# A change to a kernel

A Trainium2 kernel in raw Bass. Each change is traced through the code before it is run; then its result is given, and at the end why.

## The inputs

From the reference program:

~~~python
D_MODEL = 1024
BATCH = 1
SEQ = 1024
DEPTH = 2
EPS = 1e-5
ATTN_HEADS = 8
ATTN_KV_HEADS = 2
HEAD_DIM = 64
WINDOW = 128
ATTN_BLOCK = 128
ATTN_WIDTH = ATTN_HEADS * HEAD_DIM
KV_WIDTH = ATTN_KV_HEADS * HEAD_DIM
POOL_WINDOWS = (2, 4, 8, 16)
POOL_GROUPS = 4
POOL_WIDTH = D_MODEL // 2
POOL_GROUP_DIM = POOL_WIDTH // POOL_GROUPS
AP_IN = ATTN_WIDTH + 2 * KV_WIDTH + POOL_WIDTH
AP_OUT = ATTN_WIDTH + POOL_WIDTH
SSD_INNER = 2 * D_MODEL
SSD_HEAD_DIM = 64
SSD_HEADS = SSD_INNER // SSD_HEAD_DIM
SSD_GROUPS = 4
SSD_STATE = 128
SSD_CONV = 4
SSD_CHUNK = 128
SSD_CONV_DIM = SSD_INNER + 2 * SSD_GROUPS * SSD_STATE
SSD_IN = 2 * SSD_INNER + 2 * SSD_GROUPS * SSD_STATE + SSD_HEADS
FFN_HIDDEN = -(-8 * D_MODEL // (3 * 256)) * 256
N_EVEN = (DEPTH + 1) // 2
N_ODD = DEPTH // 2
kernel_name = "hybrid_swa_sink_pool_ssd_trunk"
_drawn_inputs = setup_inputs
def setup_inputs(seed: int = 0) -> dict:
    key = jax.random.key(seed)
    ks = jax.random.split(key, 24)
    f32 = jnp.float32
    def nrm(k, shape, scale):
        return jax.random.normal(k, shape, f32) * scale
    x = jax.random.normal(ks[0], (BATCH, SEQ, D_MODEL), f32)
    mix_norm_w = 1.0 + nrm(ks[1], (DEPTH, D_MODEL), 0.1)
    ap_w_in = nrm(ks[2], (N_EVEN, D_MODEL, AP_IN), D_MODEL ** -0.5)
    ap_sinks = nrm(ks[3], (N_EVEN, ATTN_HEADS), 0.5)
    pool_w = nrm(ks[4], (N_EVEN, POOL_GROUPS, POOL_GROUP_DIM, POOL_GROUP_DIM), POOL_GROUP_DIM ** -0.5)
    pool_scale = 1.0 + nrm(ks[5], (N_EVEN, POOL_WIDTH), 0.1)
    ap_w_out = nrm(ks[6], (N_EVEN, AP_OUT, D_MODEL), AP_OUT ** -0.5)
    ssd_w_in = nrm(ks[7], (N_ODD, D_MODEL, SSD_IN), D_MODEL ** -0.5)
    ssd_conv_w = nrm(ks[8], (N_ODD, SSD_CONV, SSD_CONV_DIM), SSD_CONV ** -0.5)
    ssd_conv_b = nrm(ks[9], (N_ODD, SSD_CONV_DIM), 0.02)
    dt0 = jnp.exp(jax.random.uniform(ks[10], (N_ODD, SSD_HEADS), f32, math.log(1e-3), math.log(1e-1)))
    ssd_dt_bias = dt0 + jnp.log(-jnp.expm1(-dt0))
    ssd_A_log = jnp.log(jax.random.uniform(ks[11], (N_ODD, SSD_HEADS), f32, 1.0, 16.0))
    ssd_D = 1.0 + nrm(ks[12], (N_ODD, SSD_HEADS), 0.1)
    ssd_norm_w = 1.0 + nrm(ks[13], (N_ODD, SSD_INNER), 0.1)
    ssd_w_out = nrm(ks[14], (N_ODD, SSD_INNER, D_MODEL), SSD_INNER ** -0.5)
    ffn_norm_w = 1.0 + nrm(ks[15], (DEPTH, D_MODEL), 0.1)
    w_gate = nrm(ks[16], (DEPTH, D_MODEL, FFN_HIDDEN), D_MODEL ** -0.5)
    w_up = nrm(ks[17], (DEPTH, D_MODEL, FFN_HIDDEN), D_MODEL ** -0.5)
    w_down = nrm(ks[18], (DEPTH, FFN_HIDDEN, D_MODEL), FFN_HIDDEN ** -0.5)
    final_norm_w = 1.0 + nrm(ks[19], (D_MODEL,), 0.1)
    return {"x": x, "mix_norm_w": mix_norm_w, "ap_w_in": ap_w_in, "ap_sinks": ap_sinks,
            "pool_w": pool_w, "pool_scale": pool_scale, "ap_w_out": ap_w_out,
            "ssd_w_in": ssd_w_in, "ssd_conv_w": ssd_conv_w, "ssd_conv_b": ssd_conv_b,
            "ssd_dt_bias": ssd_dt_bias, "ssd_A_log": ssd_A_log, "ssd_D": ssd_D,
            "ssd_norm_w": ssd_norm_w, "ssd_w_out": ssd_w_out, "ffn_norm_w": ffn_norm_w,
            "w_gate": w_gate, "w_up": w_up, "w_down": w_down, "final_norm_w": final_norm_w}
def setup_inputs(seed=0):
    import zlib
    import numpy as np
    out = dict(_drawn_inputs(seed))
    spreads = {}
    factors = {'ap_sinks': 8.0, 'ssd_conv_b': 2.99}
    for name, (base, spread) in spreads.items():
        noise = np.random.default_rng([zlib.crc32(name.encode()), seed]).standard_normal(out[name].shape)
        drawn = base * np.exp(spread * noise) if base else spread * noise
        out[name] = __import__('jax').numpy.asarray(drawn.astype(out[name].dtype))
    for name, factor in factors.items():
        out[name] = (out[name] * factor).astype(out[name].dtype)
    return out
~~~

## The kernel

This version passes the check below. Parts that the changes do not touch are left out, as marked.

~~~python
from contextlib import ExitStack
import concourse.bass as bass
from concourse import mybir
F32 = mybir.dt.float32
F32R = mybir.dt.float32r
ALU = mybir.AluOpType
ACT = mybir.ActivationFunctionType
AX_X = mybir.AxisListType.X
P = 128
EPS = 1e-5
NEG = -1e30
WINDOWS = (2, 4, 8, 16)
# ... lines 13 to 16 left out
LEAD = 4
# ... lines 18 to 22 left out
    def count(self, name, more=0):
        v = self.n[name] + more
        return v if self.i is None or not self.per.get(name) else self.i * self.per[name] + v
    def add(self, name, k=1):
        self.n[name] += k
# ... lines 28 to 35 left out
class Order:
    def __init__(self, names):
        self.at = {name: i + 1 for i, name in enumerate(names)}
        assert len(self.at) == len(names)
        self.total, self.seen = len(names), 0
    def count(self, layer, *name):
        return layer * self.total + self.at[name]
    def step(self, layer, *name):
        self.seen += 1
        assert self.seen == self.count(layer, *name), (self.seen, layer, name)
FIRST_PAIR = ("M1g", "M2g", "M1u", "M2u", "M3g", "M5g", "M6g", "M7g", "M5u", "M6u", "M4g", "M3u", "M7u")
TILE_ORDER = (0, 1, 2, 4, 3, 5, 6, 7)
NEXT_PAIR = ("M2g", "M5g", "M6g", "M3g", "M7g", "M1u", "M4g", "M2u", "M5u", "M6u", "M3u", "M7u")
def trunk(nc, x, mix_norm_w, ap_w_in, ap_sinks, pool_w, pool_scale, ap_w_out, ssd_w_in, ssd_conv_w,
          ssd_conv_b, ssd_dt_bias, ssd_A_log, ssd_D, ssd_norm_w, ssd_w_out, ffn_norm_w, w_gate, w_up,
          w_down, final_norm_w, out):
    S, DM = x.shape[1], x.shape[2]
    NT = S // P
# ... lines 54 to 83 left out
    with ExitStack() as ctx:
# ... lines 85 to 120 left out
        ps = ctx.enter_context(nc.psum_tensor("ps", [P, 8, BANK], F32))
# ... lines 122 to 248 left out
        class Piece:
            def __init__(self, n, i=None, per=0, turns=1):
                self.n, self.i, self.per = n, i, per
                all_ = [n + t * per for t in range(turns)]
                self.slot, self.raw = seq[n]
                assert all(seq[m] == seq[n] for m in all_)
                def back(m, which):
                    return next((d for d in range(1, m + 1) if seq[m - d][which] == seq[m][which]), None)
                def least(which):
                    got = [back(m, which) for m in all_]
                    return None if got[0] is None else min(got)
                self.slot_back, self.raw_back = least(0), least(1)
                def parts(m):
                    return sum(2 if k in halves else 1 for k in range(m + 1) if seq[k][1] == self.raw)
                self.parts = parts(n)
                self.parts_per = parts(n + per) - parts(n) if turns > 1 else 0
            def count(self, more=0):
                return self.n + more if self.i is None else self.i * self.per + (self.n + more)
            def raw_count(self):
                return 16 * self.parts if self.i is None else self.i * (16 * self.parts_per) + 16 * self.parts
        def pairs_of(first, nexts):
            return [(0, n) for n in first] + [(p + s, n) for p in range(1, NP) for s, n in nexts if p + s < NP]
        product_order = Order(pairs_of(FIRST_PAIR, [(0, "M1g"), (-1, "M4u")] + [(0, n) for n in NEXT_PAIR])
                              + [(NP - 1, "M4u")])
        hi_order = Order([(0, n) for n in ("M1g", "M2g", "M5g", "M1u", "M2u", "M3g", "M6g", "M7g", "M4g", "M5u",
                                           "M6u", "M3u", "M7u")]
                         + [(1, "M1g"), (0, "M4u")] + [(1, n) for n in ("M2g", "M5g", "M6g", "M3g", "M7g")]
                         + [(p + s, n) for p in range(1, NP)
                            for s, n in ((0, "M1u"), (0, "M4g"), (0, "M2u"), (0, "M5u"), (0, "M6u"), (0, "M3u"),
                                         (0, "M7u"), (1, "M1g"), (0, "M4u"), (1, "M2g"), (1, "M5g"), (1, "M6g"),
                                         (1, "M3g"), (1, "M7g")) if p + s < NP])
        lo_order = Order([(0, n) for n in ("M1g", "M2g", "M5g", "M1u", "M2u", "M3g", "M6g", "M7g", "M4g",
                                           "M5u", "M6u", "M3u", "M7u")]
                         + [(1, "M1g"), (0, "M4u")] + [(1, n) for n in ("M2g", "M5g", "M6g", "M3g", "M7g")]
                         + [(p + s, n) for p in range(1, NP)
                            for s, n in ((0, "M1u"), (0, "M4g"), (0, "M2u"), (0, "M5u"), (0, "M6u"), (0, "M3u"),
                                         (0, "M7u"), (1, "M1g"), (0, "M4u"), (1, "M2g"), (1, "M5g"), (1, "M6g"),
                                         (1, "M3g"), (1, "M7g")) if p + s < NP])
        sum_order = Order([(p, m, n) for p in range(NP) for m in "gu" for n in (5, 6, 3, 7)])
        copy_order = Order([(0, n) for n in ("M1g", "M1u", "M5g", "M6g", "M5u", "M6u")]
                           + [(p, n) for p in range(1, NP) for n in ("M1g", "M5g", "M6g", "M1u", "M5u", "M6u")])
        c_order = Order([(0, n) for n in ("11g", "11u", "half12g", "12g", "22g", "12u", "22u")]
                        + [(p, n) for p in range(1, NP) for n in ("11g", "12g", "22g", "11u", "12u", "22u")])
        silu_order = Order([(p, n) for p in range(NP) for n in ("11", "12", "22", "21")])
        h_order = Order([(p, n) for p in range(NP) for n in ("11", "12", "22", "21", "S1", "S2", "S4", "S3")])
        comb_val_order = Order([(n, i) for i in range(4) for n in ("T1", "T2", "T3", "T4")])
# ... lines 295 to 304 stand in the diff
        ADDS_TO = {"M1": ((4, 0), (4, 1), (0, 0), (0, 1)), "M2": ((4, 0),), "M5": ((4, 1), (0, 1)),
                   "M6": ((4, 1), (0, 0), (0, 1)), "M4": ((0, 0),), "M7": ((0, 0), (0, 1)), "M3": ((4, 1),)}
        add_order = Order([(n, t_, first, half) for n in DOWN for t_ in range(4) for first, half in ADDS_TO[n]])
        DOWN_ADDS = ("M5", "M6", "M4", "M7")
        d_order = Order([(j, p) for j, n in enumerate(DOWN) if n in DOWN_ADDS for p in range(NP)])
        SLICES = len(DOWN) * NP
        DMAS = {"M1": 2, "M2": 2, "M5": 3, "M6": 2, "M4": 1, "M7": 2, "M3": 1}
        def slice_dmas(j, p):
            return DMAS[DOWN[j]] + (DOWN[j] == "M4" and p == NP - 1)
# ... lines 314 to 328 left out
        def down_count(layer, j, p, t_=3):
# ... lines 330 to 345 left out
        cat_hi_done, cat_done = sem("cat_hi_done"), sem("cat_done")
# ... lines 347 to 350 left out
        v_full, po_full, po_added = sem("v_full"), sem("po_full"), sem("po_added")
        parked = [sem("parked0"), sem("parked1")]
        turn_full, t1_split = sem("turn_full"), sem("t1_split")
        comb_val_ready, comb_hi_done, comb_lo_done = sem("comb_val_ready"), sem("comb_hi_done"), sem("comb_lo_done")
# ... lines 355 to 385 left out
        def in_group(g):
            if isinstance(g, int):
                return lambda k: Piece(SSD0 + g * GP + k)
            return lambda k: Piece(SSD0 + k, g, GP, G - 1)
        block = ctx.enter_context(nc.Block())
        @block.sync
        def _(sp):
            def load(piece, *srcs):
# ... lines 394 to 400 left out
                elif len(srcs) == 2:
# ... lines 402 to 428 left out
            for n, s in enumerate(srcs):
                load(Piece(n), *s)
# ... lines 431 to 437 left out
            def ffn(layer):
# ... lines 439 to 459 left out
                def load_slice(j, p):
# ... lines 461 to 464 left out
                    elif s >= RING:
# ... lines 466 to 473 left out
                    elif n == "M2":
                        load_d(d21[p] if p < NP - 1 else d_val[i][:, :], 1, 0)
                    elif n == "M5":
                        load_d(d12[p], 0, 1)
                        load_d(d_val[i][:, :], 0, 0)
                    elif n == "M6":
                        load_d(d22[p], 1, 1)
                    elif n == "M4" and p == NP - 1:
                        load_d(d_val[i][:, :], 1, 0)
                    elif n == "M7":
# ... lines 484 to 487 left out
                parts = {5: (0, 2), 10: (2, 4), 11: (4, 6), 12: (6, 7)}
                back = {6: 0, 8: 1, 9: 2, 14: 4, 15: 5, 17: 6, 19: 7, 21: 3}
                for s in range(5, SLICES):
                    load_slice(s // NP, s % NP)
                    if s in parts:
                        for b in range(*parts[s]):
# ... lines 494 to 505 left out
            rows = ssd_w_out[0].rearrange("(j p) n -> p j n", p=P)
            def ssd_group(g):
# ... lines 508 to 515 left out
                for k in range(GP):
                    if k < NCB + BG:
                        load(piece(k), blocks[:, :, bass.ds(firsts[k], 1), :].rearrange("p k j c -> p k (j c)"))
                    else:
                        b = k - NCB - BG
                        load(piece(k), rows[:, bass.ds(g * BG + b, 1), :].rearrange("p j n -> p (j n)"))
# ... lines 522 to 539 left out
        def _(pool):
# ... lines 541 to 558 left out
                                   base=0, pattern=[[-1, P]], channel_multiplier=1).then_inc(masks_ready, 1)
            def lo(piece):
                pool.wait_ge(hi_done, piece.count(1))
                pool.tensor_tensor(w_lo[piece.slot][:, :], raw[piece.raw][:, :], f(w_hi[piece.slot][:, :]),
                                   ALU.subtract).then_inc(lo_done, 1)
            for n in range(10 + LEAD):
                lo(Piece(n))
            for j in range(2 * NT):
                pool.wait_ge(rsum_ready, j + 1)
                pr = prob[j % 3]
# ... lines 569 to 577 stand in the diff
                def p_lo_of(p, mn):
                    m, n = mn[2], int(mn[1])
                    pool.wait_ge(p_hi_done, hi_order.count(layer, p, mn))
                    v = wv[m]
                    src = {1: v[:, 0:H2, 0:P], 2: v[:, H2:, 0:P], 4: v[:, H2:, P:]}.get(n, p_val[n][:, :, :])
                    pool.tensor_tensor(p_lo[n][:, :, :], src, f(p_hi[n][:, :, :]), ALU.subtract).then_inc(p_lo_done, 1)
                    lo_order.step(layer, p, mn)
                def w_sum(p, m, n):
                    v = wv[m]
                    a11, a12, a21, a22 = v[:, 0:H2, 0:P], v[:, H2:, 0:P], v[:, 0:H2, P:], v[:, H2:, P:]
# ... lines 588 to 591 left out
                    elif p:
                        pool.wait_ge(product_full, product_order.count(layer, p - 1, f"M{n}u"))
                    elif n == 5 and layer == 0:
                        pool.wait_ge(po_full, 2 * NT)
                    elif n == 5:
# ... lines 597 to 607 left out
                def tail_lo3(i):
                    cols = slice(BANK + i * P, BANK + (i + 1) * P)
                    pool.wait_ge(comb_hi_done, comb_hi_order.count(layer, "T3", i))
# ... lines 611 to 620 left out
                p_lo_of(0, "M1u")
                p_lo_of(0, "M2u")
                p_lo_of(0, "M3g")
# ... lines 624 to 639 left out
                for p in range(1, NP + 1):
# ... lines 641 to 643 left out
                    if p < NP:
                        p_lo_of(p, "M2g")
                        sums_and_lo(p, "g")
                        p_lo_of(p, "M1u")
# ... lines 648 to 660 left out
            def ssd_group(g):
                piece = in_group(g)
                for k in range(NCB + 3):
                    lo(piece(k))
                for c in range(NT):
# ... lines 666 to 677 left out
                    for k in LO_AFTER_CHUNK.get(c, ()):
                        lo(piece(k))
# ... lines 680 to 699 left out
        def _(act):
# ... lines 701 to 704 left out
            t = Tally(unit=0, out=0, tile=0, chunk=0, loaded=0, conv=0, z=0, tail=0, group=0, ssq=0, xhi=0)
            def hi(piece, free=None, count=None):
                if free is not None:
                    act.wait_ge(free, count)
                act.wait_ge(raw_ready[piece.raw], piece.raw_count())
                act.activation(w_hi[piece.slot][:, :], raw[piece.raw][:, :], ACT.Copy).then_inc(hi_done, 1)
# ... lines 711 to 716 left out
            def norm(wait_tile, beside, tail):
                unit0 = t.n["unit"]
                def xhi(tt):
                    if tt < tail:
                        act.wait_ge(pair_full, unit0 + tt + 1)
                        src = pair(unit0 + tt)
                    else:
                        act.wait_ge(tail_full, t.count("tail", 1))
                        src = tail_pair(tt)
                        t.add("tail")
                    act.activation(xn_hi[:, :, tt * P:(tt + 1) * P], src.rearrange("p a (b c) -> p (a b) c", c=P), ACT.Copy)\
                        .then_inc(xn_hi_done, 1)
                for tt in range(NT):
                    if tt >= 3:
                        xhi(tt - 3)
                    wait_tile(tt)
                    square(tt, junk[:, :])
                    if tt in beside:
                        hi(beside[tt])
                for tt in range(NT - 3, NT):
                    xhi(tt)
                t.add("unit", tail)
                t.add("xhi", NT)
            act.wait_ge(masks_ready, PAD + 12)
            norm(lambda tt: act.wait_ge(x_loaded[tt], 16), {1: Piece(0), 3: Piece(1), 5: Piece(2), 7: Piece(3)},
                 tail=NT // 2)
            for k in range(10):
                t.add("unit", 2 if k == 7 else 1)
                hi(Piece(k + LEAD), pair_full, t.count("unit"))
# ... lines 746 to 751 left out
            NJ = 2 * NT
# ... lines 753 to 761 left out
            def v_hi(n):
                act.wait_ge(v_full, n + 1)
                act.activation(xn_hi[:, 0:QH, n * P:(n + 1) * P],
                               ps[:, 6, :].rearrange("p (h q) -> p h q", q=P), ACT.Copy).then_inc(cat_hi_done, 1)
            def pT_copy(j):
                act.wait_ge(t_full, j + 1)
                act.activation(probT[j % 2][:, :, :, :].rearrange("p a b c -> p (a b c)"),
                               flat(pT_banks(j)), ACT.Copy).then_inc(pT_ready, 1)
            exps(0, range(QH))
            exps(1, range(QH))
# ... lines 772 to 792 stand in the diff
                    if m == "u":
                        act.wait_ge(product_full, product_order.count(layer, p, f"M{n}g"))
                    elif p:
                        act.wait_ge(product_full, product_order.count(layer, p - 1, f"M{n}u"))
                    elif n not in (1, 2, 5):
                        act.wait_ge(out_full, 2 * NT * (1 + layer * G))
                    v = wv[m]
                    if n in (1, 2, 4):
                        act.wait_ge(wv_loaded[m], 16 * (layer * NP + p + 1))
                        src = {1: v[:, 0:H2, 0:P], 2: v[:, H2:, 0:P], 4: v[:, H2:, P:]}[n]
                    else:
                        act.wait_ge(sum_ready, sum_order.count(layer, p, m, n))
                        src = p_val[n][:, :, :]
                    act.activation(p_hi[n][:, :, :], src, ACT.Copy).then_inc(p_hi_done, 1)
                    hi_order.step(layer, p, mn)
                o, n_norm = t.n["out"], 1 + 2 * layer
                def split(ins, *name):
                    ins.then_inc(comb_hi_done, 1)
                    comb_hi_order.step(layer, *name)
                def xhi(tt):
                    q, cols = TILE_ORDER.index(tt), slice(tt * P, (tt + 1) * P)
                    banks = turn_banks(layer, q)
                    act.wait_ge(turn_full, NT * layer + q + 1)
                    act.activation(xn_hi[:, :, cols], banks.rearrange("p a (b c) -> p (a b) c", c=P), ACT.Copy)\
                        .then_inc(xn_hi_done, 1)
                    t.add("xhi")
                    lo_k, hi_k = (banks[:, r, :].rearrange("p (k c) -> p k c", c=P) for r in range(2))
                    split(act.activation(comb_val[:, :, cols], lo_k, ACT.Copy), "B11", tt)
                    split(act.activation(t4_val[:, :, cols], hi_k, ACT.Copy), "B21", tt)
                def tail_first(i):
# ... lines 823 to 825 left out
                    split(act.activation(comb_val[:, :, cols], lo_k, ACT.Copy), "B12", i)
                    split(act.activation(xn_hi[:, H2:, cols], hi_k, ACT.Copy), "B22", i)
                def tail_hi1(i):
                    cols = slice(BANK + i * P, BANK + (i + 1) * P)
                    act.wait_ge(comb_val_ready, comb_val_order.count(layer, "T1", i))
                    split(act.activation(xn_hi[:, 0:H2, cols], t1_val[:, :, cols], ACT.Copy), "T1", i)
                def tail_hi2(i):
                    cols = slice(i * P, (i + 1) * P)
                    act.wait_ge(comb_val_ready, comb_val_order.count(layer, "T2", i))
                    split(act.activation(comb_hi[:, :, cols], comb_val[:, :, cols], ACT.Copy), "T2", i)
                def tail_hi3(i):
                    cols = slice(BANK + i * P, BANK + (i + 1) * P)
                    act.wait_ge(comb_val_ready, comb_val_order.count(layer, "T3", i))
                    split(act.activation(comb_hi[:, :, cols], comb_val[:, :, cols], ACT.Copy), "T3", i)
                def tail_hi4(i):
                    cols = slice(i * P, (i + 1) * P)
                    act.wait_ge(comb_val_ready, comb_val_order.count(layer, "T4", i))
                    split(act.activation(t4_hi[:, :, cols], t4_val[:, :, cols], ACT.Copy), "T4", i)
                def park_and_square(q):
# ... lines 845 to 849 left out
                    elif layer:
# ... lines 851 to 855 left out
                for q in range(6):
                    if q >= 3:
                        xhi(TILE_ORDER[q - 3])
                    park_and_square(q)
                    if q == 2:
                        p_hi_of(0, "M1g")
                    if q == 3:
                        p_hi_of(0, "M2g")
                    if q == 4:
# ... lines 865 to 886 stand in the diff
                    bank, blk = {1: (bank_a(layer, m), "11"), 5: (bank_m5(p, m), "22"),
                                 6: (bank_a(layer, m), "12")}[n]
                    act.wait_ge(product_full, product_order.count(layer, p, mn))
                    if p:
                        act.wait_ge(h_ready, h_order.count(layer, p - 1, blk))
                    elif mn == "M1g":
                        for i in range(2):
                            act.wait_ge(parked[i], 16 * (layer + 1) * NT // 2)
                    act.activation((gv if m == "g" else uv)[blk], bank, ACT.Copy).then_inc(t_copied, 1)
                    copy_order.step(layer, p, mn)
                def silu(p, blk):
                    if blk == "21":
                        act.wait_ge(product_full, product_order.count(layer, p, "M4g"))
                        if p:
                            act.wait_ge(h_ready, h_order.count(layer, p - 1, "21"))
                        src = bank_a(layer, "g")
                    else:
                        act.wait_ge(c_ready, c_order.count(layer, p, blk + "g"))
                        src = gv[blk]
# ... lines 906 to 915 stand in the diff
                p_hi_of(0, "M4g")
                copy_out(0, "M5g")
                for i in range(4):
                    tail_hi4(i)
                copy_out(0, "M6g")
                p_hi_of(0, "M5u")
                p_hi_of(0, "M6u")
                silu(0, "11")
                p_hi_of(0, "M3u")
                p_hi_of(0, "M7u")
# ... lines 926 to 928 left out
                p_hi_of(1, "M1g")
                silu(0, "21")
                p_hi_of(0, "M4u")
                p_hi_of(1, "M2g")
                copy_out(0, "M6u")
                p_hi_of(1, "M5g")
                p_hi_of(1, "M6g")
                p_hi_of(1, "M3g")
                p_hi_of(1, "M7g")
                for p in range(1, NP):
                    last = p == NP - 1
                    copy_out(p, "M1g")
                    p_hi_of(p, "M1u")
                    p_hi_of(p, "M4g")
                    p_hi_of(p, "M2u")
                    copy_out(p, "M5g")
                    p_hi_of(p, "M5u")
                    copy_out(p, "M6g")
                    p_hi_of(p, "M6u")
                    silu(p, "11")
                    p_hi_of(p, "M3u")
                    p_hi_of(p, "M7u")
                    silu(p, "12")
                    copy_out(p, "M1u")
                    if not last:
                        p_hi_of(p + 1, "M1g")
                    silu(p, "22")
                    silu(p, "21")
                    p_hi_of(p, "M4u")
                    if not last:
                        p_hi_of(p + 1, "M2g")
                    copy_out(p, "M5u")
                    if not last:
                        p_hi_of(p + 1, "M5g")
                    copy_out(p, "M6u")
                    if not last:
                        p_hi_of(p + 1, "M6g")
                        p_hi_of(p + 1, "M3g")
                        p_hi_of(p + 1, "M7g")
# ... lines 968 to 1001 left out
            def plain_xhi(tt):
# ... lines 1003 to 1005 left out
                t.add("xhi")
# ... lines 1007 to 1012 left out
            hi(Piece(SSD0))
# ... lines 1014 to 1019 left out
            hi(Piece(SSD0 + 1))
            plain_xhi(6)
            plain_xhi(7)
            for k in range(2, LEAD):
                hi(Piece(SSD0 + k))
# ... lines 1025 to 1041 left out
            def ssd_group(g, last=False):
                piece = in_group(g)
                act.wait_ge(gc_ready, t.count("group", 1))
                for k in range(NCB):
# ... lines 1046 to 1049 left out
                    if k == 0:
                        hi(piece(LEAD))
                    if k < 4:
                        hi(piece(LEAD + 1 + k))
# ... lines 1054 to 1063 left out
                for c in range(NT):
# ... lines 1065 to 1068 left out
                    for odd in range(2):
                        rows = slice(64 * odd, 64 * odd + 64)
                        ins = act.activation(eacs[c % 2][rows, :, :], m[rows, odd::2, :], ACT.Exp)
# ... lines 1072 to 1083 left out
                    for k in HI_AFTER_CHUNK.get(c, ()):
                        hi(piece(k))
# ... lines 1086 to 1101 left out
                if not last:
                    hi(piece(GP))
# ... lines 1104 to 1113 left out
                if not last:
                    t.add("out", 2 * NT)
                    for k in range(1, LEAD):
                        hi(piece(GP + k), out_full, t.count("out"))
# ... lines 1118 to 1130 left out
        def _(pe):
# ... lines 1132 to 1164 left out
            def ffn_T(layer, q):
# ... lines 1166 to 1168 left out
                elif q == 7:
                    pe.wait_ge(out_added, t.count("out"))
                elif q >= 2:
# ... lines 1172 to 1175 left out
            def turn_free(layer, q):
# ... lines 1177 to 1179 left out
                else:
                    pe.wait_ge(comb_lo_done, comb_lo_order.count(layer, "B22", tt - 4))
                    pe.wait_ge(comb_val_ready, comb_val_order.count(layer, "T3", tt - 4))
            def plain_T(tt):
# ... lines 1184 to 1188 left out
                elif tt == 1:
                    pe.wait_ge(down_added, add_order.count(0, "M7", 3, 0, 1))
                elif tt == 5:
# ... lines 1192 to 1203 left out
                pe.wait_ge(lo_done, piece.count(1))
                p = begin_unit()
                columns(p[:, 0, :], piece, 0)
                columns(p[:, 1, :], piece, 1).then_inc(pair_full, 1)
            def rows(bank, n, parts, first=True, last=True):
                tok, col = slice(n // 2 * P, (n // 2 + 1) * P), slice(n % 2 * BANK, (n % 2 + 1) * BANK)
                for k, (a_hi, a_lo, slot) in enumerate(parts):
                    ins = mm3(bank, a_hi[:, tok], a_lo[:, tok], w_hi[slot][:, col], w_lo[slot][:, col],
                              first and k == 0, last and k == len(parts) - 1)
                return ins
# ... lines 1214 to 1221 stand in the diff
                    if n % 2 and n // 2 >= 2:
                        ffn_T(0, n // 2 - 2)
            pe.wait_ge(masks_ready, 12 + PAD)
            for tt in range(NT // 2):
                first_T(tt)
            firsts = []
            for k in range(2):
                pe.wait_ge(lo_done, k + 1)
                firsts.append(begin_unit())
                if k == 0:
                    pe.wait_ge(pair_freed, NT // 2)
                columns(firsts[k][:, 0, :], Piece(k), 0, range(5))
                for tt in range(NT // 2 + 2 * k, NT // 2 + 2 * k + 2):
                    first_T(tt, tail=True)
                columns(firsts[k][:, 0, :], Piece(k), 0, range(5, NK))
# ... lines 1237 to 1242 left out
            for k in range(2):
                columns(firsts[k][:, 1, :], Piece(k), 1).then_inc(pair_full, 1)
            for k in range(2, 10):
                project(Piece(k))
# ... lines 1247 to 1260 left out
            NJ = 2 * NT
# ... lines 1262 to 1270 left out
            pooled = [(xn_hi[:, 4 + b, :], xn_lo[:, 4 + b, :], Piece(10 + b).slot) for b in range(4)]
            def pooled_out(j):
                if j:
                    pe.wait_ge(po_added, j)
                rows(ps[:, 7, :], j, pooled).then_inc(po_full, 1)
            def prob_T(j):
                pe.wait_ge(p_normed, j + 1)
                if j >= NJ - 2:
                    pe.wait_ge(pair_freed, t.count("unit"))
                elif j:
                    pe.wait_ge(pT_ready, j)
                pT = pT_banks(j).rearrange("p a (h q) -> p (a h) q", q=P)
                for kt in range(2):
                    for h in range(QH):
                        ins = pe.transpose(pT[:, QH * kt + h, :], prob[j % 3][:, h, kt * P:(kt + 1) * P], ident[:, :])
                ins.then_inc(t_full, 1)
            def values(n):
                pe.wait_ge(pT_ready, 2 * n + 2)
                if n:
                    pe.wait_ge(cat_done, n)
# ... lines 1291 to 1295 left out
            early = {}
            def early_out(n):
                early[n] = ps[:, 4 + n, :]
                rows(early[n], n, parts[:2], last=False)
            parts = [(xn_hi[:, b, :], xn_lo[:, b, :], Piece(14 + b).slot) for b in range(4)]
            scores(0)
            pe.wait_ge(lo_done, 14)
            pooled_out(0)
            pooled_out(1)
            scores(1)
            for n in range(NT - 1):
                prob_T(2 * n)
                pooled_out(2 * n + 2)
                prob_T(2 * n + 1)
                pooled_out(2 * n + 3)
                values(n)
# ... lines 1312 to 1328 stand in the diff
                def product(p, mn):
                    m, n = mn[2], int(mn[1])
                    pe.wait_ge(p_lo_done, lo_order.count(layer, p, mn))
                    if p == 0:
                        if mn == "M1g":
                            turn_free(layer, 4)
                        elif mn == "M1u":
                            turn_free(layer, 5)
                        elif mn == "M3g":
                            pe.wait_ge(comb_lo_done, comb_lo_order.count(layer, "B22", 3))
                            turn_free(layer, 6)
                        elif mn == "M5g":
                            pe.wait_ge(comb_lo_done, comb_lo_order.count(layer, "T1", 3))
                            turn_free(layer, 7)
                        elif mn == "M6g":
                            pe.wait_ge(comb_lo_done, comb_lo_order.count(layer, "T2", 3))
                        elif mn == "M7g":
                            pe.wait_ge(comb_pool_done, comb_pool_order.count(layer, "T3lo", 2))
                            pe.wait_ge(comb_lo_done, comb_lo_order.count(layer, "T3", 3))
                        elif mn == "M4g":
                            pe.wait_ge(comb_lo_done, comb_lo_order.count(layer, "T4", 3))
                    elif n == 1:
# ... lines 1351 to 1354 left out
                    elif n == 2:
                        pe.wait_ge(c_ready, c_order.count(layer, p - 1, "11" + m))
                    elif n == 5:
# ... lines 1358 to 1360 left out
                    elif n == 3 and (p, m) != (0, "g"):
                        pe.wait_ge(t_copied, copy_order.count(layer, p, "M5" + m))
                    elif n == 7:
                        pe.wait_ge(t_copied, copy_order.count(layer, p, "M6" + m))
                    elif n == 4:
# ... lines 1366 to 1368 left out
                    starts = n in (1, 2, 5) or (p, mn) == (0, "M3g")
# ... lines 1370 to 1396 left out
                product(0, "M1u")
                product(0, "M2u")
                product(0, "M3g")
# ... lines 1400 to 1407 left out
                for p in range(1, NP):
# ... lines 1409 to 1413 left out
                    product(p, "M3g")
                    product(p, "M7g")
                    product(p, "M1u")
# ... lines 1417 to 1426 left out
                for s in range(1, SLICES):
# ... lines 1428 to 1430 left out
                    if layer == 0 and s // NP == 6:
                        if s % NP == 4:
                            plain_T(0)
                        elif s % NP == 5:
                            plain_T(1)
                        elif s % NP == 7:
                            plain_T(2)
                        elif s % NP == 8:
# ... lines 1439 to 1451 left out
            columns(b_unit[:, 0, :], Piece(SSD0), 0)
# ... lines 1453 to 1460 left out
            columns(b_unit[:, 1, :], Piece(SSD0), 1, range(3))
# ... lines 1462 to 1465 left out
            columns(b_unit[:, 1, :], Piece(SSD0), 1, range(3, NK)).then_inc(pair_full, 1)
            pe.wait_ge(lo_done, SSD0 + 2)
            c_unit = begin_unit()
            columns(c_unit[:, 0, :], Piece(SSD0 + 1), 0, range(5))
# ... lines 1470 to 1478 left out
            columns(c_unit[:, 0, :], Piece(SSD0 + 1), 0, range(5, NK))
            columns(c_unit[:, 1, :], Piece(SSD0 + 1), 1).then_inc(pair_full, 1)
            def ssd_group(g, last=False):
# ... lines 1482 to 1486 left out
                def z_half(i):
                    n, dst = i // 2, ps[:, Z_BANKS[i // 2 % 3], :]
                    if i % 2 == 0:
# ... lines 1490 to 1493 left out
                        elif n == 7:
# ... lines 1495 to 1585 left out
        def _(dve):
            t = Tally(unit=0, out=0, tile=0, conv=0, z=0, chunk=0, half=0, carry=0, group=0, rms=0, tail=0,
                      step=0, xhi=0)
# ... lines 1589 to 1622 left out
            def first_norm(tail):
                unit0, tail0 = t.n["unit"], t.n["tail"]
                def make(tt):
                    if tt - 2 >= tail:
                        dve.wait_ge(tail_full, tail0 + tt - 1 - tail)
                    elif tt >= 2:
                        dve.wait_ge(pair_full, unit0 + tt - 1)
                    normed(0, tt, xn[tt % 2][:, :], norm_w).then_inc(xn_ready, 1)
                def lo(tt):
                    dve.wait_ge(xn_hi_done, tt + 1)
                    tok = slice(tt * P, (tt + 1) * P)
                    src = pair(unit0 + tt) if tt < tail else tail_pair(tt)
                    ins = dve.tensor_tensor(xn_lo[:, :, tok], src.rearrange("p a (b c) -> p (a b) c", c=P),
                                            f(xn_hi[:, :, tok]), ALU.subtract)
                    if tt < tail:
                        freed(ins)
                    else:
                        ins.then_inc(tail_split, 1)
                        t.add("tail")
                for tt in range(NT):
                    if tt >= 3:
                        lo(tt - 3)
                    if tt >= 1:
                        make(tt - 1)
                lo(NT - 3)
                make(NT - 1)
                for tt in range(NT - 2, NT):
                    lo(tt)
                t.add("xhi", NT)
# ... lines 1652 to 1654 left out
            def ffn(layer, outs):
# ... lines 1656 to 1658 left out
                def lo(tt):
                    q, tok = TILE_ORDER.index(tt), slice(tt * P, (tt + 1) * P)
                    dve.wait_ge(xn_hi_done, t.n["xhi"] + 1)
                    dve.wait_ge(comb_hi_done, comb_hi_order.count(layer, "B21", tt))
                    dve.tensor_tensor(xn_lo[:, :, tok], turn_banks(layer, q).rearrange("p a (b c) -> p (a b) c", c=P),
                                      f(xn_hi[:, :, tok]), ALU.subtract).then_inc(t1_split, 1)
                    t.add("xhi")
# ... lines 1666 to 1668 left out
                def low(ins, *name):
                    ins.then_inc(comb_lo_done, 1)
                    comb_lo_order.step(layer, *name)
# ... lines 1672 to 1674 left out
                def tail_t1(i):
                    lo_k, hi_k, c1, c2 = views(i)
                    dve.wait_ge(comb_hi_done, comb_hi_order.count(layer, "B12", i))
                    value(dve.tensor_tensor(t1_val[:, :, c2], lo_k, comb_val[:, :, c1], ALU.subtract), "T1", i)
                def tail_t2(i):
                    lo_k, hi_k, c1, c2 = views(i)
                    dve.wait_ge(comb_val_ready, comb_val_order.count(layer, "T1", i))
                    dve.wait_ge(comb_hi_done, comb_hi_order.count(layer, "B22", i))
                    value(dve.tensor_tensor(comb_val[:, :, c1], hi_k, t1_val[:, :, c2], ALU.subtract), "T2", i)
                def tail_t3(i):
                    lo_k, hi_k, c1, c2 = views(i)
                    value(dve.tensor_tensor(comb_val[:, :, c2], hi_k, comb_val[:, :, c2], ALU.subtract), "T3", i)
                def tail_b22(i):
                    lo_k, hi_k, c1, c2 = views(i)
                    low(dve.tensor_tensor(xn_lo[:, H2:, c2], hi_k, f(xn_hi[:, H2:, c2]), ALU.subtract), "B22", i)
                def tail_t4(i):
                    lo_k, hi_k, c1, c2 = views(i)
                    dve.wait_ge(comb_val_ready, comb_val_order.count(layer, "T2", i))
                    value(dve.tensor_tensor(t4_val[:, :, c1], t4_val[:, :, c1], comb_val[:, :, c1], ALU.subtract), "T4", i)
                def tail_lo1(i):
                    lo_k, hi_k, c1, c2 = views(i)
                    dve.wait_ge(comb_hi_done, comb_hi_order.count(layer, "T1", i))
                    low(dve.tensor_tensor(xn_lo[:, 0:H2, c2], t1_val[:, :, c2], f(xn_hi[:, 0:H2, c2]), ALU.subtract),
                        "T1", i)
                def tail_lo2(i):
                    lo_k, hi_k, c1, c2 = views(i)
                    dve.wait_ge(comb_hi_done, comb_hi_order.count(layer, "T2", i))
                    low(dve.tensor_tensor(comb_lo[:, :, c1], comb_val[:, :, c1], f(comb_hi[:, :, c1]), ALU.subtract),
                        "T2", i)
                def tail_lo3(i):
                    lo_k, hi_k, c1, c2 = views(i)
                    dve.wait_ge(comb_hi_done, comb_hi_order.count(layer, "T3", i))
                    low(dve.tensor_tensor(comb_lo[:, :, c2], comb_val[:, :, c2], f(comb_hi[:, :, c2]), ALU.subtract),
                        "T3", i)
                def tail_lo4(i):
                    lo_k, hi_k, c1, c2 = views(i)
                    dve.wait_ge(comb_hi_done, comb_hi_order.count(layer, "T4", i))
                    low(dve.tensor_tensor(t4_lo[:, :, c1], t4_val[:, :, c1], f(t4_hi[:, :, c1]), ALU.subtract), "T4", i)
                for q in range(6):
                    outs(q)
                    if q >= 1:
                        make(q - 1)
                    if q >= 3:
                        lo(TILE_ORDER[q - 3])
                tail_t1(0)
                tail_t2(0)
                tail_t3(0)
# ... lines 1722 to 1747 stand in the diff
                def tmp_of(blk, m):
                    return (gv if m == "g" else uv)[blk]
                def c_block(p, blk, m):
                    n, c, bank = {"11": (2, 1, bank_b(layer, m)), "12": (3, 6, bank_c(m)), "22": (7, 5, bank_a(layer, m))}[blk]
                    if (p, blk, m) == (0, "12", "g"):
                        dve.wait_ge(t_copied, copy_order.count(layer, 0, "M6g"))
                        dve.tensor_tensor(tmp_of(blk, m), bank, tmp_of(blk, m), ALU.add).then_inc(c_ready, 1)
                        c_order.step(layer, 0, "half12g")
                        dve.wait_ge(c_ready, c_order.count(layer, 0, "half12g"))
                        n, bank = 5, bank_m5(0, "g")
# ... lines 1758 to 1788 left out
                def slice_sum(j, p):
# ... lines 1790 to 1795 left out
                    elif n == "M6":
                        ins = dve.tensor_tensor(d12[p], d22[p], d12[p], ALU.subtract)
                    elif n == "M4":
# ... lines 1799 to 1826 left out
                def plain_lo(tt):
                    tok = slice(tt * P, (tt + 1) * P)
                    dve.wait_ge(xn_hi_done, t.n["xhi"] + 1)
                    dve.tensor_tensor(xn_lo[:, :, tok], nt_banks(tt).rearrange("p a (b c) -> p (a b) c", c=P),
                                      f(xn_hi[:, :, tok]), ALU.subtract).then_inc(nt_split, 1)
                    t.add("xhi")
# ... lines 1833 to 1861 left out
                for s in range(4, SLICES):
# ... lines 1863 to 1875 left out
                    elif p >= (7 if j == 1 else 4) or taken < sum(4 * len(ADDS_TO[n]) for n in DOWN[:max(j - 1, 0)]):
# ... lines 1877 to 1949 left out
            NJ = 2 * NT
# ... lines 1951 to 1969 left out
            def v_lo(n):
                tok = slice(n * P, (n + 1) * P)
                dve.wait_ge(cat_hi_done, 4 + n + 1)
                dve.tensor_tensor(xn_lo[:, 0:QH, tok], ps[:, 6, :].rearrange("p (h q) -> p h q", q=P),
                                  f(xn_hi[:, 0:QH, tok]), ALU.subtract).then_inc(cat_done, 1)
            def pooled_add(j):
                dst = xres[:, j // 2, j % 2 * BANK:(j % 2 + 1) * BANK]
                dve.wait_ge(po_full, j + 1)
# ... lines 1978 to 1995 left out
            dve.wait_ge(po_added, NJ)
# ... lines 1997 to 2036 left out
            def ssd_group(g, last=False):
# ... lines 2038 to 2113 left out
                def lo(b, h):
                    half = slice(h * BANK, (h + 1) * BANK)
                    dve.wait_ge(y_hi_done, t.count("z", BG * h + b + 1))
                    dve.scalar_tensor_tensor(y_lo[:, b, half], yx[:, b, half], gc[:, GC_NW + b:GC_NW + b + 1],
                                             f(y_hi[:, b, half]), ALU.mult, ALU.subtract).then_inc(y_split, 1)
# ... lines 2119 to 2125 left out
                def outs(tt):
# ... lines 2127 to 2130 left out
                    if tt < 2:
                        lo(2 * tt, 1)
                        lo(2 * tt + 1, 1)
# ... lines 2134 to 2138 left out
                for b in range(BG - 1):
                    lo(b, 0)
# ... lines 2141 to 2143 left out
                lo(BG - 1, 0)
# ... lines 2145 to 2175 left out
~~~

## The check

Each version is built for the chip and then run in the instruction-level simulator with its race detector on. The run must end, and the outputs must be finite and agree with the reference within bounds. A version can fail by a data race, a semaphore race, a deadlock, NaN or inf, wrong values, a read of memory that it has not written, or a refusal by the build. The simulator fills memory that was never written with NaN and refuses most reads of bytes that still belong to an earlier tile.

## Change 1, to the kernel above

~~~diff
--- before.py
+++ after.py
@@ -295,10 +295,10 @@
         comb_hi_order = Order([("B11", 0), ("B21", 0), ("B11", 1), ("B21", 1), ("B11", 2), ("B21", 2), ("B12", 0), ("B22", 0),
                                ("T1", 0), ("B11", 3), ("B21", 3), ("T2", 0), ("T3", 0),
                                ("B12", 1), ("B22", 1), ("T1", 1), ("B12", 2), ("B22", 2), ("T2", 1), ("T1", 2),
-                               ("B12", 3), ("B22", 3), ("T2", 2), ("T1", 3), ("T3", 1), ("T3", 2),
-                               ("T2", 3), ("T3", 3), ("T4", 0), ("T4", 1), ("T4", 2), ("T4", 3)])
-        comb_lo_order = Order([("B22", 0), ("T1", 0), ("T2", 0), ("B22", 1), ("T1", 1), ("T2", 1),
-                               ("B22", 2), ("T1", 2), ("T2", 2), ("B22", 3), ("T1", 3), ("T2", 3),
+                               ("B12", 3), ("B22", 3), ("T2", 2), ("T1", 3), ("T2", 3), ("T3", 1),
+                               ("T3", 2), ("T3", 3), ("T4", 0), ("T4", 1), ("T4", 2), ("T4", 3)])
+        comb_lo_order = Order([("B22", 0), ("T1", 0), ("T2", 0), ("B22", 1), ("T1", 1), ("B22", 2),
+                               ("T2", 1), ("T1", 2), ("B22", 3), ("T1", 3), ("T2", 2), ("T2", 3),
                                ("T3", 3), ("T4", 0), ("T4", 1), ("T4", 2), ("T4", 3)])
         comb_pool_order = Order([("T3lo", 0), ("T3lo", 1), ("T3lo", 2)])
         DOWN = ("M1", "M2", "M5", "M6", "M4", "M7", "M3")
@@ -569,9 +569,8 @@
                 pool.tensor_tensor(pr[:, :, :], pr[:, :, :],
                                    row_sum[j % 3].unsqueeze(2).to_broadcast([P, QH, 2 * P]), ALU.mult)\
                     .then_inc(p_normed, 1)
-                if j == 1:
-                    lo(Piece(14))
-                    lo(Piece(15))
+                if j in (3, 5):
+                    lo(Piece(14 + (j - 3) // 2))
             for n in range(10 + LEAD + 2, NA):
                 lo(Piece(n))
             def ffn(layer):
@@ -772,21 +771,22 @@
             for n in range(NT):
                 if n >= 1:
                     v_hi(n - 1)
+                if n == NT - 1:
+                    hi(Piece(12 + LEAD), po_full, NJ)
                 pT_copy(2 * n)
+                if n == NT - 1:
+                    hi(Piece(13 + LEAD))
                 if n + 1 < NT:
                     exps(2 * n + 2, range(0, 2))
                 pT_copy(2 * n + 1)
                 if n + 1 < NT:
                     exps(2 * n + 2, range(2, QH))
                     exps(2 * n + 3, range(QH))
-                if n == 0:
-                    hi(Piece(10 + LEAD))
-                    hi(Piece(11 + LEAD))
-            hi(Piece(12 + LEAD), po_full, NJ)
+                if n in (1, 2):
+                    hi(Piece(9 + n + LEAD))
             v_hi(NT - 1)
             t.add("unit", NJ)
             load_norm_w(norm_wf, ffn_norm_w[0])
-            hi(Piece(13 + LEAD))
             def ffn(layer):
                 def p_hi_of(p, mn):
                     m, n = mn[2], int(mn[1])
@@ -865,22 +865,22 @@
                         p_hi_of(0, "M5g")
                 tail_first(0)
                 tail_hi1(0)
+                xhi(3)
                 park_and_square(6)
-                xhi(3)
                 tail_hi2(0)
                 tail_hi3(0)
                 tail_first(1)
                 park_and_square(7)
                 t.add("out", 2 * NT)
-                p_hi_of(0, "M1u")
                 tail_hi1(1)
                 tail_first(2)
+                p_hi_of(0, "M1u")
                 tail_hi2(1)
                 p_hi_of(0, "M2u")
                 tail_hi1(2)
+                p_hi_of(0, "M3g")
                 tail_first(3)
                 tail_hi2(2)
-                p_hi_of(0, "M3g")
                 tail_hi1(3)
                 def copy_out(p, mn):
                     m, n = mn[2], int(mn[1])
@@ -906,10 +906,10 @@
                     act.activation(gv[blk], src, ACT.Silu).then_inc(gate_ready, 1)
                     silu_order.step(layer, p, blk)
                 copy_out(0, "M1g")
+                tail_hi2(3)
                 p_hi_of(0, "M6g")
                 tail_hi3(1)
                 tail_hi3(2)
-                tail_hi2(3)
                 p_hi_of(0, "M7g")
                 tail_hi3(3)
                 copy_out(0, "M1u")
@@ -1214,8 +1214,11 @@
             def outputs(late, parts, early):
                 for n in range(2 * NT):
                     place_n = 2 * TILE_ORDER[n // 2] + n % 2
-                    if n < len(early):
+                    if n in early:
                         ins = rows(early[n], place_n, late, first=False)
+                    elif n == 2:
+                        pe.wait_ge(cat_done, NT)
+                        ins = rows(ps[:, 6, :], place_n, parts)
                     else:
                         ins = rows(begin_out(), place_n, parts)
                     ins.then_inc(out_full, 1)
@@ -1312,17 +1315,15 @@
                 if n + 2 < NT:
                     scores(n + 2)
             prob_T(NJ - 2)
-            prob_T(NJ - 1)
             pe.wait_ge(lo_done, NA - 2)
             pe.wait_ge(pT_ready, NJ - 2)
             early_out(0)
             early_out(1)
+            prob_T(NJ - 1)
             pe.wait_ge(po_added, NJ)
             early_out(3)
             values(NT - 1)
-            pe.wait_ge(cat_done, NT)
-            early_out(2)
-            t.add("out", len(early))
+            t.add("out", len(early) + 1)
             pe.wait_ge(lo_done, NA)
             outputs(parts[2:], parts, early)
             def ffn(layer):
@@ -1722,26 +1723,32 @@
                 tail_b22(0)
                 outs(6)
                 make(5)
+                tail_t4(0)
+                tail_lo1(0)
                 lo(3)
                 make(6)
+                tail_lo2(0)
                 outs(7)
-                tail_lo1(0)
-                tail_t4(0)
-                tail_lo2(0)
+                tail_t1(1)
+                tail_t2(1)
+                tail_t3(1)
+                tail_b22(1)
                 make(7)
-                for i in range(1, 3):
-                    tail_t1(i)
-                    tail_t2(i)
-                    tail_t3(i)
-                    tail_b22(i)
-                    tail_lo1(i)
-                    tail_t4(i)
-                    tail_lo2(i)
+                tail_lo1(1)
+                tail_t4(1)
+                tail_t1(2)
+                tail_t2(2)
+                tail_t3(2)
+                tail_b22(2)
+                tail_lo2(1)
+                tail_lo1(2)
+                tail_t4(2)
                 tail_t1(3)
                 tail_b22(3)
                 tail_t2(3)
                 tail_lo1(3)
                 tail_t3(3)
+                tail_lo2(2)
                 tail_t4(3)
                 tail_lo2(3)
                 tail_lo3(3)
~~~

### Trace

1. The hunks, in order.
 - `comb_hi_order`: `("T2", 3)` now precedes `("T3", 1)`. `comb_lo_order`: `("B22", 2)` precedes `("T2", 1)`, and `("T2", 2)` follows `("T1", 3)`.
 - Pool attention loop: `lo(Piece(14))` runs at j=3 and `lo(Piece(15))` at j=5, both formerly at j=1.
 - ACT attention loop: `hi` of pieces 14 and 15 at n=1 and n=2; piece 16 before `pT_copy(14)`; piece 17 before `pT_copy(15)`.
 - ACT ffn head: `xhi(3)` goes before `park_and_square(6)`; `M1u` goes after `tail_first(2)`; `M3g` goes before `tail_first(3)`.
 - ACT: `tail_hi2(3)` goes before `p_hi_of(0, "M6g")`.
 - PE `outputs`: test `n in early`, and a branch for n=2 on bank 6.
 - PE attention end: `prob_T(NJ - 1)` later, `early_out(2)` gone, count `len(early) + 1`.
 - DVE ffn head: the tails are interleaved with `make` and `outs`.

2. Does the ACT issue order equal the new `comb_hi_order`? `xhi` at q=3,4,5 gives B11/B21 of 0,1,2. Then come B12 0, B22 0, T1 0, and `xhi(3)` gives B11 3, B21 3. Then T2 0, T3 0, B12 1, B22 1, T1 1, B12 2, B22 2, T2 1, T1 2, B12 3, B22 3, T2 2, T1 3. After `copy_out(0, "M1g")`: T2 3, then T3 1, T3 2, T3 3, then the four T4. The list is identical, so the assertion in `step` holds.

3. Does DVE match `comb_lo_order`? B22 0, T1 0, T2 0, then `tail_b22(1)`, `tail_lo1(1)`, `tail_b22(2)`, `tail_lo2(1)`, `tail_lo1(2)`, `tail_b22(3)`, `tail_lo1(3)`, `tail_lo2(2)`, `tail_lo2(3)`, `tail_lo3(3)`. It matches. `comb_val_order` wants T1,T2,T3,T4 for each i. DVE gives t1,t2,t3 of 0, t4(0), t1,t2,t3 of 1, t4(1), then 2, then 3. It matches.

4. Do the lo counts still cover the readers? `M3g` waits B22 3, now 9; all four B22 are within 9. `M5g` waits T1 3, now 10; T1 0..3 are at 2,5,8,10. T2 2 is no longer implied at 10, but `M6g` waits T2 3 at 12, which covers every T2. `T1` lives in `xn_lo[:, 0:H2, c2]` and `T2` in `comb_lo[:, :, c1]`, so separate waits suffice by the names. The operand lines of `product` are left out.

5. `hi_order`: M1g, M2g, M5g, then M1u, M2u, M3g, M6g, M7g, M4g. The moved ACT calls keep that sequence.

6. Pool against ACT in attention: can `lo(Piece(14))` at j=3 block what ACT needs before `hi(Piece(14))`? ACT at n=1 does `pT_copy(3)`, needing t_full 4, from `prob_T(3)`, needing p_normed 4. Pool raises that at j=3 before `lo`. The exps reach 5; their `prob[2]` and `row_sum[2]` belong last to j=2, already normalised. At n=2, exps 7 uses index 1, last used by j=4, while Pool waits after j=5. No cycle shows; the wait lines of `exps` are left out.

7. Pieces 14 and 15 are split later, so their slots' earlier readers are only further in the past. Their reader is PE after `pe.wait_ge(lo_done, NA - 2)`, with NA=18, since pieces 16 and 17 are the last. Count 16 is complete with piece 15.

8. Does `hi(Piece(12 + LEAD), po_full, NJ)` before `pT_copy(14)` deadlock? ACT first passes `v_hi(6)`, which waits v_full 7. `values(6)` is issued after `pooled_out(14)` and `pooled_out(15)` on PE, so po_full 16 is already met on PE's in-order completion of matmuls. No wait is added. Piece 17 comes later on ACT, behind that same po_full wait. Pieces 14 and 15 keep their slots for `parts`, and no other weight rows are read between po_full 16 and the old place of `hi(17)` except those of 14 and 15.

9. Can `hi(17)` wait for a load that needs later ACT work? A raw buffer's previous owner needs at most `lo(16)`. Pool reaches it after j=15, which needs rsum_ready 16. ACT's exps 15 was issued at n=6. `lo(16)` needs hi_done 17, earlier on ACT. Nothing in this chain depends on `pT_copy(15)`. The load waits are left out.

10. PE end: `early_out(0)` and `early_out(1)` write banks 4 and 5 before `prob_T(15)` instead of after. The old code issued `prob_T(14)` and `(15)` without waiting for pT_ready 15, and each waits pair_freed, so these two use the freed score banks. Their exact banks are left out, but the old order already put `early_out` beside unread pT(14) and pT(15). The guard for pT(13), `pT_ready, NJ - 2`, still precedes `early_out(0)`.

11. `early` has keys 0,1,3. n=0 and n=1 add `late` to tile 0. The cat_done NT wait no longer precedes them, but `values(7)` waited cat_done 7, which covers tile 0. n=2: `pe.wait_ge(cat_done, NT)`, then `rows(ps[:, 6, :], 2, parts)` with first=True.
 - Is bank 6 still read? `v_hi(7)` and `v_lo(7)` read it; `v_lo` raises cat_done to 8 after waiting on `v_hi`. Both readers are ordered.
 - The Trainium skill's PSUM page says a first flag clears only its own bank on the written quadrants. The open groups in banks 4, 5 and 7 are therefore untouched.
 - n=3 continues bank 7 with first=False. `t.add("out", 4)` equals the old count, so `begin_out` rotates as before, and out_full rises in order 0..3.
 - `pe.wait_ge(lo_done, NA)` precedes the use of pieces 16 and 17 in n=2.

12. Ffn head deadlock, DVE side. `lo(3)` waits B21 3: ACT `xhi(3)` waits turn_full of turn 4, which needs `make(4)`, issued at q=5. `make(6)` then needs `park_and_square(6)`, now right after `xhi(3)`; it needs `outs(6)`, earlier on DVE. `tail_lo2(0)` needs T2 0, which ACT issues after park 6. No cycle.

13. `tail_t1(1)` before `make(7)` waits B12 1, from `tail_first(1)` on turn 5. Turn 5 needs `make(5)`, issued before. ACT issues `tail_first(1)` before `park_and_square(7)`, which needs `outs(7)`, before `tail_t1(1)` on DVE. `make(7)` follows. In `outputs` turn 5 comes after row n=15, whose banks need earlier `outs` only. Turn 7 needs out_added and earlier turns' freeing, all before `make(7)` or ahead of it.

14. `p_hi_of(0, "M1u")` after `tail_first(2)`: it would hang if PE put `M1u` before turn 6. The printed run `product(0, "M1u")`, `M2u`, `M3g` has nothing between, and `M3g` waits B22 3, which needs turn 7. Both turns are therefore issued before `M1u`. Only M1g and M2g can precede them, and their hi halves are at q=2 and q=3.

15. `M3g` before `tail_first(3)` needs sum 3g. Pool's `p_lo_of(0, "M1u")`, `M2u`, `M3g` are adjacent, so sum 3g sits before `M1u`'s lo and cannot wait on anything issued after `M3g` on ACT, unless a left-out wait in `w_sum` does so. `M2u` waits product M2g, which needs no tail 3 value.

16. `tail_hi2(3)` before `M6g`: T2 3 on DVE follows `tail_lo1(2)` and `tail_lo2(1)`, both fed by earlier ACT splits, and B22 3, earlier too. DVE's `tail_lo2(2)` needs T2 2, before `tail_hi1(3)` on ACT. It closes.

17. Data in the moved tails: `tail_t4(0)` waits T2 0, and B21 0 is before B22 0, already waited. `tail_t3(1)` overwrites `comb_val` at c2 after B12 1. It rests on the wait in `tail_t1(1)` just before. One new overlap is that `tail_t1(1)`, `t2(1)`, `t3(1)` and `b22(1)` may run while ACT squares unit 7, formerly kept apart by `make(7)`. By name the buffers differ from what the square writes; the allocations are left out.

18. Weighing: both order tables agree exactly with their code, every count still covers its reader, and the cross-engine waits form no cycle. The riskiest new access is the full write of bank 6 at n=2, closed by `pe.wait_ge(cat_done, NT)`. The residual risk is a hidden alias or wait in steps 15 and 17. The forecast is a pass.

Verdict before the run: it passes the check (chance of passing: 83 in 100).

### Result

The version failed with a data race.

~~~text
PsumBankConflict: PSUM bank conflict (core 0): DVE READ(ps) and the earlier Activation READ(ps) both use PSUM bank 7, partitions 0-31, and nothing orders them: the earlier instruction is Activation instruction #209 and engine DVE is only synchronized with Activation instructions through #208.
Prior Instruction I-3257 : ACT Activation out=[dt.float32r@xn_hi_set+4992:[[8192, 128], [1024, 4], [1, 128]]] in=[dt.float32@ps_set+3584:[[4096, 128], [1, 512]], 0, 1, 0] func=ActivationFunctionType.Copy  update:S[comb_hi_done]++1
Current Instruction I-16760 : DVE TensorTensor out=[dt.float32r@xn_lo_set+4992:[[8192, 128], [1024, 4], [1, 128]]] in=[dt.float32@ps_set+3584:[[4096, 128], [1, 512]], dt.float32@xn_hi_set+4992:[[8192, 128], [1024, 4], [1, 128]]] op=AluOpType.subtract  update:S[comb_lo_done]++1
~~~

## Trying a fix

The message sets Activation instruction #209 (I-3257), a Copy from PSUM bank 7, against a DVE subtract reading the same bank; DVE is synchronized only through #208. Offset 4992 is 4·1024 + 512 + 3·128, so both are the B22 halves of i = 3: `tail_first(3)` and `tail_b22(3)`. `tail_b22` has no wait. For i = 0, 1, 2 it follows `tail_t2(i)`, which waits for B22 i, but `tail_b22(3)` follows only `tail_t1(3)`, which waits for B12 3, one count short. Formerly `tail_lo2(2)` came earlier and waited for T2 2, which stands after B22 3 in `comb_hi_order`. Moving `tail_lo2(2)` behind `tail_t3(3)` removed that cover. The repair must order B22 i before this read; a wait inside `tail_b22` does so and keeps the new order.

~~~diff
--- before.py
+++ after.py
@@ -1687,4 +1687,5 @@
                     value(dve.tensor_tensor(comb_val[:, :, c2], hi_k, comb_val[:, :, c2], ALU.subtract), "T3", i)
                 def tail_b22(i):
+                    dve.wait_ge(comb_hi_done, comb_hi_order.count(layer, "B22", i))
                     lo_k, hi_k, c1, c2 = views(i)
                     low(dve.tensor_tensor(xn_lo[:, H2:, c2], hi_k, f(xn_hi[:, H2:, c2]), ALU.subtract), "B22", i)
~~~

The wait covers both the shared bank 7 and the read of `xn_hi` that B22 3 writes, in both layers. It adds no cycle: ACT issues B22 3 directly after B12 3, which `tail_t1(3)` already awaits, and for the other i the count was awaited in `tail_t2(i)`. No semaphore total changes. The remaining risk is a second lost cover later in the feed-forward part or behind left-out lines; the other printed tail functions keep their waits or a predecessor that has them. Chance of passing: 85 in 100.

The patched version passed the check.

The run confirms that ordering B22 3 before `tail_b22(3)` closes the reported race and that the rest of change 1 passes the check; the patched version was not run on a chip. The wait cures the fault. For i = 0, 1, 2 it repeats a count that `tail_t2(i)` already awaited, so it adds no order there. Nothing of the change is given up. No hunk was tested alone.

## Why change 1 failed

The rule comes from the message: two engines' accesses to one PSUM bank and the same partitions must be ordered, reads against reads included. Before the change a wait for a later ACT count, `("T2", 2)`, ordered this pair by chance of position.

A chip is exposed as well: the Trainium skill's PSUM page says overlapping ScalarE and VectorE reads of one bank and quadrant raise an error and mostly return wrong data. DVE could also subtract a stale `xn_hi` (not run).

The trace in hindsight. Step 3 states true matches but stopped short, and the false conclusion stands in step 18. Step 3 checked only the matches with `comb_lo_order` and `comb_val_order`. They prove only the order in which DVE increments its own semaphores, not that DVE has waited for ACT. No step quoted the body of `tail_b22`, which prints no `wait_ge`, and step 17 checked the first tails without reaching i=3.

Walking DVE's latest wait on `comb_hi_done` would have shown it. In a layer's `comb_hi_order`, `("B12", 3)` is entry 21, `("B22", 3)` is 22 and `("T2", 2)` is 23. Before `tail_b22(3)` the highest count awaited fell from 23 to 21, and the read needs 22.

Step 18's "every count still covers its reader" is false for this pair. The counts 9, 10 and 12 in step 4 recount correctly, but they guard PE, not DVE. Step 11 also calls the groups in banks 4 and 5 open at n=2. The rows of n=0 and n=1 have closed them by then, and only the group in bank 7 is open; its conclusion that no open group is cleared stands.

To carry over. When a reordering moves an instruction that waits on another engine, list each instruction that it used to precede and whose own waits do not cover what it touches, and recompute the highest count that its engine has already awaited. Agreement with the order table of its own increments does not show this.
